# A change to a kernel

A Trainium2 kernel in Tile. Each change is traced through the code before it is run; then its result is given, and at the end why.

## The inputs

From the reference program:

~~~python
D_MODEL = 1024
BATCH = 1
SEQ = 512
DEPTH = 2
GRID_W = 64
CTX_LEN = 256
D_MIX = D_MODEL
N_MIXERS = 4
GROUP_W = D_MIX // N_MIXERS
N_PARTS = 10
D_IN = N_PARTS * GROUP_W
CONV_A_K = 31
DIFF_HEADS = 4
DIFF_DQK = GROUP_W // (2 * DIFF_HEADS)
DIFF_DV = 2 * DIFF_DQK
ROPE_HALF = DIFF_DQK // 2
ROPE_BASE = 10000.0
Q_BLOCK = 128
CHUNK = 128
SG_GROUPS = 4
SG_DIM = GROUP_W // SG_GROUPS
CONV_D_K = 3
D_FF = 4 * D_MODEL
EPS = 1e-6
kernel_name = 'hybrid_parallel_group_dit_block'
_drawn_inputs = setup_inputs
def setup_inputs(seed: int = 0) -> dict:
    key = jax.random.key(seed)
    ks = jax.random.split(key, 32)
    def nrm(k, shape, scale):
        return jax.random.normal(k, shape, jnp.float32) * scale
    def gain(k, shape):
        return 1.0 + nrm(k, shape, 0.05)
    return {
        'x': nrm(ks[0], (BATCH, SEQ, D_MODEL), 1.0),
        'c': nrm(ks[1], (BATCH, D_MODEL), 1.0),
        'ctx': nrm(ks[2], (BATCH, CTX_LEN, D_MODEL), 1.0),
        'c_ctx': nrm(ks[3], (D_MODEL,), 1.0),
        'ada_w': nrm(ks[4], (DEPTH, D_MODEL, 6 * D_MODEL), 0.5 * D_MODEL ** -0.5),
        'ada_b': nrm(ks[5], (DEPTH, 6 * D_MODEL), 0.01),
        'norm1_g': gain(ks[6], (DEPTH, D_MODEL)),
        'norm2_g': gain(ks[7], (DEPTH, D_MODEL)),
        'w_in': nrm(ks[8], (DEPTH, D_MODEL, D_IN), D_MODEL ** -0.5),
        'conv_a_w': nrm(ks[9], (DEPTH, CONV_A_K, GROUP_W), CONV_A_K ** -0.5),
        'conv_a_b': nrm(ks[10], (DEPTH, GROUP_W), 0.01),
        'ln_a_g': gain(ks[11], (DEPTH, GROUP_W)),
        'ln_a_b': nrm(ks[12], (DEPTH, GROUP_W), 0.01),
        'lam_q1': nrm(ks[13], (DEPTH, DIFF_DQK), 0.1),
        'lam_k1': nrm(ks[14], (DEPTH, DIFF_DQK), 0.1),
        'lam_q2': nrm(ks[15], (DEPTH, DIFF_DQK), 0.1),
        'lam_k2': nrm(ks[16], (DEPTH, DIFF_DQK), 0.1),
        'subln_g': gain(ks[17], (DEPTH, DIFF_DV)),
        'sg_ln_g': gain(ks[18], (DEPTH, GROUP_W)),
        'sg_ln_b': nrm(ks[19], (DEPTH, GROUP_W), 0.01),
        'sg_w': nrm(ks[20], (DEPTH, SG_GROUPS, CHUNK, CHUNK), CHUNK ** -0.5),
        'sg_b': gain(ks[21], (DEPTH, SG_GROUPS, CHUNK)),
        'conv_d_w': nrm(ks[22], (DEPTH, CONV_D_K, GROUP_W), CONV_D_K ** -0.5),
        'w_out': nrm(ks[23], (DEPTH, D_MIX, D_MODEL), D_MIX ** -0.5),
        'mlp_w1': nrm(ks[24], (DEPTH, D_MODEL, D_FF), D_MODEL ** -0.5),
        'mlp_w2': nrm(ks[25], (DEPTH, D_FF, D_MODEL), D_FF ** -0.5),
        'final_g': gain(ks[26], (D_MODEL,)),
    }
def setup_inputs(seed=0):
    import zlib
    import numpy as np
    out = dict(_drawn_inputs(seed))
    spreads = {}
    factors = {'conv_a_b': 8.0,
     'ln_a_g': 7.343,
     'ln_a_b': 64.0,
     'lam_q1': 8.0,
     'lam_k1': 27.147,
     'lam_q2': 8.0,
     'lam_k2': 8.0,
     'subln_g': 7.619,
     'sg_ln_g': 8.0,
     'sg_ln_b': 64.0,
     'sg_b': 7.574,
     'norm2_g': 3.571}
    for name, (base, spread) in spreads.items():
        noise = np.random.default_rng([zlib.crc32(name.encode()), seed]).standard_normal(out[name].shape)
        drawn = base * np.exp(spread * noise) if base else spread * noise
        out[name] = __import__('jax').numpy.asarray(drawn.astype(out[name].dtype))
    for name, factor in factors.items():
        out[name] = (out[name] * factor).astype(out[name].dtype)
    return out
~~~

## The kernel

This version passes the check below. Parts that the changes do not touch are left out, as marked.

~~~python
import heapq
import math
from contextlib import ExitStack
import concourse.bass as bass
import concourse.tile as tile
from concourse import mybir
from concourse._compat import with_exitstack
F32 = mybir.dt.float32
F32R = mybir.dt.float32r
BF16 = mybir.dt.bfloat16
AF = mybir.ActivationFunctionType
ALU = mybir.AluOpType
AX = mybir.AxisListType
PSUM = bass.MemoryType.PSUM
D = 1024
NL = 512
NC = 256
NT = NL + NC
DEPTH = 2
EPS = 1e-6
NBUF = 45
NPAD = 5
PADW = 15 + NL + 15 + NC + 15
RESERVE = 2
POOL_TAPS = 12
N_ATT = 12
ADA_GAP = (6000.0, 6000.0, 6000.0)
X_PAD = 3
N_MORE = 4
SPILL = (4, 5, 6)
SAVE_GAP = 4000.0
POOL_K = (1, 3, 5, 7)
RES_MOD = 2
SLACK = 0.0
CTX_LAG = 1
START = (0, "x", 4, 5, 1, "w", "c", 6, 7, 2, 8, 9, 3, 10, 11)
ROW0 = ("vp", "vv", "vp", "vv", "vp", "vv", "vp", "vv")
N_WT = 3
N_RAW, N_ARAW = 2, 3
S_G1, S_G2, S_CAW, S_CAB, S_LAG, S_LAB, S_CDW, S_SUB, S_ADAB = 0, 8, 16, 78, 80, 82, 84, 90, 91
N_SMALL = 91 + 48
GELU_C = 0.044715
GELU_S = math.sqrt(2.0 / math.pi)
SQ_D = 32.0 ** -0.5
K_OUT = [0, 1, 4, 5, 6, 7, 2, 3]
PRIO = {
    "weight_split": 1, "pe_main": 50, "ada_row": 45, "ada_rest": 45,
    "conv_dve": 30, "conv_pool": 30, "conv_norm": 20,
    "ev_aval": 10, "ev_agate": 10, "ev_cg": 10, "ev_xin": 10, "ev_bg": 3, "ev_u": 12, "ev_sv": 12, "ev_v": 8, "ev_qk": 8,
    "attention": 9, "attn_sub": 9, "attn_unit": 8, "attn_pv": 7, "attn_norm": 6,
    "residual": 10, "residual_ap": 14, "split_y": 2, "norm_third": 4, "norm_split": 3, "on_pool": 3, "affine": 3,
    "ev_ff": 10, "two": 14, "final_norm": 3, "group": 1, "ada_start": 2, "ada_turn": 1, "startup": 20, "cond_bcast": 7,
}
HAM_NS, HAM_COLS = 10240 / 3, 3060
class Ev:
    def __init__(self):
        self.t = None
        self.waiting = []
class Plan:
    def __init__(self):
        self.now = 0.0
        self.heap = []
        self.seq = 0
        self.prio = {}
        self.cols = {}
        self.current = 0
        self.asked = {e: [] for e in ("pe", "dve", "act", "pool")}
        self.taken = {e: False for e in self.asked}
        self.serving = {e: False for e in self.asked}
        self.taken["dma"] = False
        self.clock = {"pe": 0.0, "dve": 0.0, "act": 0.0, "pool": 0.0, "dma": 1700.0}
    def spawn(self, gen, at=None, prio=None):
        if gen not in self.prio:
            self.prio[gen] = PRIO.get(gen.__name__, self.current) if prio is None else prio
        self.seq += 1
        heapq.heappush(self.heap, (self.now if at is None else at, self.seq, gen))
    def op(self, eng, ns, lat=70.0):
        t = max(self.now, self.clock[eng]) + ns
        self.clock[eng] = t
        self.taken[eng] = False
        return t + lat
    def pe(self, cols, ns):
        w = int(max(self.now, self.clock["pe"]) / HAM_NS)
        if self.cols.get(w - 1, 0) < HAM_COLS:
            ns *= 2
        self.cols[w] = self.cols.get(w, 0) + cols
        return self.op("pe", ns, 150)
    def turn(self, eng):
        q = self.asked[eng]
        if not q and not self.taken[eng] and self.clock[eng] <= self.now:
            self.taken[eng] = True
            return
        ev = Ev()
        self.seq += 1
        heapq.heappush(q, (self.current, self.seq, ev))
        if not self.serving[eng]:
            self.serving[eng] = True
            self.spawn(self.serve(eng), prio=0)
        yield ev
    def serve(self, eng):
        while self.asked[eng]:
            if self.clock[eng] > self.now:
                yield self.clock[eng]
                continue
            if not self.taken[eng]:
                self.taken[eng] = True
                self.fire(heapq.heappop(self.asked[eng])[2])
            yield self.now
        self.serving[eng] = False
    def fire(self, ev, t=None):
        ev.t = self.now if t is None else max(t, self.now)
        for g in ev.waiting:
            self.spawn(g, ev.t)
        ev.waiting = []
    def run(self):
        while self.heap:
            t, _, g = heapq.heappop(self.heap)
            self.now = max(self.now, t)
            self.current = self.prio[g]
            try:
# ... lines 121 to 125 left out
            if isinstance(r, Ev):
                if r.t is None:
                    r.waiting.append(g)
                else:
                    self.spawn(g, max(r.t, self.now))
            else:
                self.spawn(g, max(r, self.now))
class Res:
    def __init__(self, plan, n, reserve=0, name=""):
        self.plan, self.free, self.reserve, self.name = plan, n, reserve, name
        self.queue = []
    def get(self, n=1, long=False):
        ev = Ev()
        self.queue.append((n, long, ev))
        self.serve()
        return ev
    def serve(self):
        rest = []
        for n, long, ev in self.queue:
            if self.free - n >= (self.reserve if long is True else int(long)):
                self.free -= n
                self.plan.fire(ev)
            else:
                rest.append((n, long, ev))
        self.queue = rest
    def put(self, n=1, at=None):
        def g():
            yield self.plan.now if at is None else at
            self.free += n
            self.serve()
        self.plan.spawn(g())
@with_exitstack
def hybrid_dit_kernel(
# ... lines 159 to 161 left out
    ctxT: bass.AP,
    ccol: bass.AP,
    ada0: bass.AP,
    adaT: bass.AP,
    small: bass.AP,
    fing: bass.AP,
    sgc: bass.AP,
    lamp: bass.AP,
    rope: bass.AP,
    ident: bass.AP,
    w_in: bass.AP,
    wo1: bass.AP,
# ... lines 174 to 177 left out
):
    nc = tc.nc
    P = Plan()
    const = ctx.enter_context(tc.tile_pool(name="const", bufs=1))
    ring = ctx.enter_context(tc.tile_pool(name="ring", bufs=3))
    pool = ctx.enter_context(tc.tile_pool(name="pool", bufs=NBUF))
    tiny = ctx.enter_context(tc.tile_pool(name="tiny", bufs=3))
    psp = ctx.enter_context(tc.tile_pool(name="psp", bufs=2, space=PSUM))
    ps1 = ctx.enter_context(tc.tile_pool(name="ps1", bufs=1, space=PSUM))
# ... lines 187 to 192 left out
    r_ring = Res(P, 3, name="ring")
    r_acc = Res(P, 2, name="acc")
    r_s = Res(P, 2, name="s")
    r_T = Res(P, 1, name="T")
    r_pv = Res(P, 1, name="pv")
    def buf(shape, dt=F32, name="buf"):
        return pool.tile(shape, dt, tag="u", name=name)
    def pad(name, dt=F32):
        return pool.tile([128, PADW], dt, tag="pad", bufs=NPAD, name=name)
    def bits(ap):
        return ap.bitcast(F32)
    def width(ap):
        n = 1
        for d in ap.shape[1:]:
            n *= d
        return n
    def v_tt(out, in0, in1, op):
        yield from P.turn("dve")
        nc.vector.tensor_tensor(out=out, in0=in0, in1=in1, op=op)
        return P.op("dve", 68 + 1.042 * width(out))
    def v_stt(out, in0, s, in1, op0, op1):
        yield from P.turn("dve")
        nc.vector.scalar_tensor_tensor(out=out, in0=in0, scalar=s, in1=in1, op0=op0, op1=op1)
        return P.op("dve", 130 + 1.042 * width(out))
    def v_ts(out, in0, s1, s2, op0, op1=None, psum=False):
        yield from P.turn("dve")
        if op1 is None:
            nc.vector.tensor_scalar(out=out, in0=in0, scalar1=s1, scalar2=None, op0=op0)
        else:
            nc.vector.tensor_scalar(out=out, in0=in0, scalar1=s1, scalar2=s2, op0=op0, op1=op1)
        return P.op("dve", 68 + (1.042 if psum else 0.52) * width(out))
    def v_copy(out, in_):
        yield from P.turn("dve")
        nc.vector.tensor_copy(out, in_)
        return P.op("dve", 68 + 0.52 * width(out))
    def act(out, in_, func, bias=None, scale=1.0, accum=None):
        kw = {}
        ptr = 0
        if bias is not None:
            kw["bias"] = bias
            ptr += 1
        if not isinstance(scale, float):
            ptr += 1
        if accum is not None:
            kw["accum_out"] = accum
            ptr += 1
        yield from P.turn("act")
        nc.scalar.activation(out=out, in_=in_, func=func, scale=scale, **kw)
        return P.op("act", 70 + 0.834 * width(out) + 70 * ptr)
    def a_copy(out, in_):
        yield from P.turn("act")
        nc.scalar.copy(out, in_)
        return P.op("act", (95 if width(out) > 600 else 55) + 0.834 * width(out))
    def p_tt(out, in0, in1, op):
        yield from P.turn("pool")
        nc.gpsimd.tensor_tensor(out=out, in0=in0, in1=in1, op=op)
        return P.op("pool", 100 + 2.16 * width(out) if op != ALU.pow else 300 + 165 * width(out))
    def p_ts(out, in0, s1, s2, op0, op1):
        yield from P.turn("pool")
        nc.gpsimd.tensor_scalar(out=out, in0=in0, scalar1=s1, scalar2=s2, op0=op0, op1=op1)
        return P.op("pool", 100 + 1.1 * width(out))
    def mm(out, lhsT, rhs, start, stop, ns=None):
        yield from P.turn("pe")
        nc.tensor.matmul(out, lhsT, rhs, start=start, stop=stop)
        n = width(out)
        passes = 1 if lhsT.dtype == F32R else 4
        return P.pe(n * passes, ns or max(n, 120) * passes / 2.4 + 2.5)
    def dma(out, in_, eng=None):
        (eng or nc.sync).dma_start(out=out, in_=in_)
        return P.op("dma", max(width(out) * 1.43, 60), 2300)
    id_sb = const.tile([128, 128], F32, name="id_sb")
    few = const.tile([128, 9], F32, name="few")
    ones, halves, mhalf, mean_w = few[:, 0:2], few[:, 2:4], few[:, 4:8], few[:, 8:9]
    fin_sb = const.tile([128, 8], F32, name="fin_sb")
    sc = const.tile([128, 8, 2], F32, name="sc")
    cbt = [const.tile([128, D], F32, name=f"cbt{s}") for s in range(2)]
    sm = [const.tile([128, N_SMALL], F32, name=f"sm{l}") for l in range(DEPTH)]
    md = [const.tile([128, 2, 48], F32, name=f"md{l}") for l in range(DEPTH)]
    gain1 = [const.tile([128, 2, 8], F32, name=f"gain1_{l}") for l in range(DEPTH)]
    gain2 = [const.tile([128, 2, 8], F32, name=f"gain2_{l}") for l in range(DEPTH)]
    fl = [const.tile([128, 6], F32, name=f"fl{l}") for l in range(DEPTH)]
    neglam, subg, lah = ([f[:, a:b] for f in fl] for a, b in ((0, 1), (1, 2), (2, 6)))
    caw = [sm[l][:, S_CAW:S_CAW + 62] for l in range(DEPTH)]
    X = {}
    xev = {}
    dram = ctx.enter_context(tc.tile_pool(name="dram", bufs=1, space=bass.MemoryType.DRAM))
    ysave = dram.tile([128, 8, NT], F32, name="ysave")
    xsave = dram.tile([128, 8, NL], F32, name="xsave")
    qk_dram = {(l, p): dram.tile([2, 3, 128, NT], F32, name=f"qk{l}{p}") for l in range(DEPTH) for p in range(2)}
    ev_cb = Ev()
    xp = {"n": NPAD}
    def x_get(k):
        return r_pad.get() if k >= 8 - xp["n"] else r_buf.get(1, True)
    def x_tile(k):
        return pad(f"x{k}") if k >= 8 - xp["n"] else buf([128, NT], name=f"x{k}")
    def x_put(t=None):
        r_pad.put(xp["n"], t)
        r_buf.put(8 - xp["n"], t)
        xp["n"] = X_PAD
    def cond_bcast():
        for s in range(2):
            for half in range(2):
                yield r_acc.get()
                p_ = acc_tile("acc", "cb")
                for j in range(4):
                    t = yield from mm(p_[:, j * 128:(j + 1) * 128], sc[:, half * 4 + j, s:s + 1].to_broadcast([128, 128]), id_sb,
                           True, True)
                yield t
                t = yield from a_copy(cbt[s][:, half * 512:(half + 1) * 512], p_)
                r_acc.put(1, t)
        P.fire(ev_cb, t)
    k_ev = [Ev() for _ in range(8)]
    k_left = [2] * 8
    def k_ready(k, t):
        k_left[k] -= 1
        if not k_left[k]:
            P.fire(k_ev[k], t)
    def ada_start():
        for b in range(4):
            yield r_acc.get()
            pm = acc_tile("acc", "am")
            for k in range(8):
                while not a0_q:
                    yield a0_ev[0]
                raw, t, n = a0_q[0]
                yield t
                a0_q.pop(0)
                t = yield from mm(pm[0:2, 0:256], sc[:, k, :], raw, k == 0, k == 7)
                r_att.put(n, t)
            P.spawn(ada_turn(b, pm, t))
    a0_q = []
    a0_ev = [Ev()]
    a0_done = Ev()
    def start_load(xl):
        def scale(b):
            for k in range(0, 8, 3):
                n = min(3, 8 - k)
                yield r_att.get()
                raw = buf([128, n, 256], name="a0")
                t = dma(raw, ada0[b, :, k:k + n])
                for j in range(n):
                    a0_q.append((raw[:, j], t, int(j == n - 1)))
                ev, a0_ev[0] = a0_ev[0], Ev()
                P.fire(ev)
        def shift(k):
            yield r_araw.get()
            raw = ring.tile([128, D], F32, tag="raw", bufs=N_RAW + N_ARAW, name="raw")
            P.spawn(row_start(k, raw, dma(raw, adaT[0, k])))
        for what in START:
            if what == "x":
                for k in range(8):
                    P.fire(xl[0][k], dma(X[k][:, 0:NL], xT[:, k]))
            elif what == "c":
                for k in range(8):
                    P.fire(xl[1][k], dma(X[k][:, NL:NT], ctxT[:, k]))
            elif what == "w":
                P.spawn(weight_loader())
                yield P.now + 1.0
            elif what < 4:
                yield from scale(what)
            else:
                yield from shift(what - 4)
        P.fire(a0_done)
    def row_start(k, raw, t):
        yield t
        yield ev_cb
        yield from row_work(0, k, ROW0[k], raw)
        t = yield from v_tt(md[0][:, :, k:k + 1], md[0][:, :, k:k + 1],
                            sm[0][:, S_ADAB + k:S_ADAB + k + 1].unsqueeze(1).to_broadcast([128, 2, 1]), ALU.add)
        k_ready(k, t)
    def ada_turn(b, pm, t):
        yield t
        yield r_buf.get()
        m2 = buf([2, 256], name="m2")
        t = yield from a_copy(m2, pm[0:2, 0:256])
        r_acc.put(1, t)
        yield t
        yield r_T.get()
        tp = acc_tile("T", "mt")
        for j in range(2):
            t = yield from mm(tp[:, 2 * j:2 * j + 2], m2[:, j * 128:(j + 1) * 128], id_sb[0:2, 0:2], True, True)
        r_buf.put(1, t)
        yield t
        v = tp[:, 0:4].rearrange("p (j s) -> p s j", j=2)
        r = 8 + 2 * b
        t = yield from v_tt(md[0][:, :, r:r + 2], v,
                 sm[0][:, S_ADAB + r:S_ADAB + r + 2].unsqueeze(1).to_broadcast([128, 2, 2]), ALU.add)
        r_T.put(1, t)
        t = yield from v_stt(gain1[0][:, :, 2 * b:2 * b + 2], md[0][:, :, r:r + 2], 1.0,
                  sm[0][:, S_G1 + 2 * b:S_G1 + 2 * b + 2].unsqueeze(1).to_broadcast([128, 2, 2]), ALU.add, ALU.mult)
        for j in range(2):
            k_ready(2 * b + j, t)
    nc.vector.memset(mhalf, -0.5)
    nc.scalar.activation(out=ones, in_=mhalf[:, 0:2], func=AF.Tanh)
    nc.scalar.dma_start(out=sc, in_=ccol)
    nc.scalar.dma_start(out=id_sb, in_=ident)
    for l in range(DEPTH):
        nc.scalar.dma_start(out=sm[l], in_=small[l])
    nc.scalar.dma_start(out=fin_sb, in_=fing)
    nc.vector.memset(ones, 1.0)
    nc.vector.memset(mean_w, 1.0 / 256.0)
    nc.vector.memset(halves, 0.0)
    nc.vector.memset(halves[0:64, 0:1], 1.0)
    nc.vector.memset(halves[64:128, 1:2], 1.0)
    def ada_row(l, r, engs, done):
        yield ev_cb
        yield r_araw.get()
        raw = ring.tile([128, D], F32, tag="raw", bufs=N_RAW + N_ARAW, name="raw")
        yield dma(raw, adaT[l, r])
        P.fire(done, (yield from row_work(l, r, engs, raw)))
    def row_work(l, r, engs, raw):
        yield r_buf.get()
        dump = buf([128, D], BF16, name="dump")
        t1 = P.now
        for s, e in enumerate(engs):
            if e == "v":
                yield from P.turn("dve")
                nc.vector.tensor_tensor_reduce(
                    out=dump, in0=raw, in1=cbt[s], op0=ALU.mult, op1=ALU.add, scale=1.0, scalar=0.0,
                    accum_out=md[l][:, s, r:r + 1])
                t = P.op("dve", 1140, 160)
                t1 = max(t1, t)
                yield t
            else:
                t = yield from p_tt(raw, raw, cbt[s], ALU.mult)
                yield t
                t = yield from act(raw, raw, AF.Copy, accum=md[l][:, s, r:r + 1])
                t1 = max(t1, t)
                yield t
        r_araw.put(1, t1)
        r_buf.put(1, t1)
        return t1
    def ada_fin(l, a, b, streams):
        for s in streams:
            yield from v_tt(md[l][:, s, a:b], md[l][:, s, a:b], sm[l][:, S_ADAB + a:S_ADAB + b], ALU.add)
            for p, g, dst in ((1, S_G1, gain1), (4, S_G2, gain2)):
                lo, hi = max(a, 8 * p), min(b, 8 * p + 8)
                if lo < hi:
                    yield from v_stt(dst[l][:, s, lo - 8 * p:hi - 8 * p], md[l][:, s, lo:hi], 1.0,
                          sm[l][:, g + lo - 8 * p:g + hi - 8 * p], ALU.add, ALU.mult)
        return P.clock["dve"] + 70
    def layer_consts(l, lam_sb):
        lam_init = 0.8 - 0.6 * math.exp(-0.3 * l)
        pr = lam_sb[:, DEPTH + l, 0:2]
        yield from v_tt(pr, lam_sb[:, l, 0:4:2], lam_sb[:, l, 1:4:2], ALU.mult)
        sm2 = tiny.tile([128, 2], F32, tag="lsm", bufs=1, name="lsm")
        yield from P.turn("dve")
        nc.vector.tensor_reduce(out=sm2, in_=pr, axis=AX.X, op=ALU.add)
        P.op("dve", 140)
        ex = tiny.tile([128, 2], F32, tag="lex", bufs=1, name="lex")
        yield from act(ex, sm2, AF.Exp)
        yield from v_tt(neglam[l], ex[:, 1:2], ex[:, 0:1], ALU.subtract)
        yield from v_ts(neglam[l], neglam[l], -lam_init, None, ALU.add)
        yield from v_ts(caw[l], sm[l][:, S_CAW:S_CAW + 62], 0.5, None, ALU.mult)
        yield from v_ts(lah[l], sm[l][:, S_LAG:S_LAG + 4], 0.5, None, ALU.mult)
        yield from v_ts(subg[l], sm[l][:, S_SUB:S_SUB + 1], 1.0 - lam_init, None, ALU.mult)
    order = []
    wev = []
    wt_ = {}
    def weight_loader():
        for i in range(len(order)):
            yield r_raw.get()
            raw = ring.tile([128, D], F32, tag="raw", bufs=N_RAW + N_ARAW, name="raw")
            t = dma(raw, order[i])
            P.spawn(weight_split(i, raw, t))
            while i - state["split"] > 1:
                yield state["split_ev"]
            if i == 1:
                yield a0_done
    state = {"split": -1, "split_ev": Ev()}
    split_turn = {}
    def weight_split(i, raw, t):
# ... lines 465 to 468 left out
        wh = ring.tile([128, 8, 128], F32R, tag="wh", name="wh")
        whf = wh.rearrange("p k m -> p (k m)")
        wl = ring.tile([128, 8, 128], F32R, tag="wl", name="wl")
# ... lines 472 to 481 left out
    def chunk():
        i = nxt["i"]
        nxt["i"] += 1
        return i
    def mm3(out, wh, wl, ah, al, start, stop):
        yield from mm(out, wh, ah, start, False)
        yield from mm(out, wh, al, False, False)
        return (yield from mm(out, wl, ah, False, stop))
    class Act:
        def __init__(self):
            self.hi = self.lo = self.made = None
            self.ev = [Ev(), Ev(), Ev()]
        def make(self, name):
            self.hi = buf([128, NT], F32R, name=name + "h")
            self.lo = buf([128, NT], F32R, name=name + "l")
    def thirds(t0, n):
        return range(t0 // 256, (t0 + n) // 256)
    def proj(p_, off, units, acts, t0, n):
        for k, ((wh, wl, j), a) in enumerate(zip(units, acts)):
            for s in thirds(t0, n):
                if a.ev[s].t is None or a.ev[s].t > P.now:
                    yield a.ev[s]
            t = yield from mm3(p_[:, t0 - off:t0 - off + n], wh[:, j], wl[:, j], a.hi[:, t0:t0 + n], a.lo[:, t0:t0 + n],
                    k == 0, k == len(units) - 1)
        return t
    def pair(cs, acts, spans, done):
        ps = []
        for c in cs:
            yield wev[c]
            yield r_s.get()
            ps.append(acc_tile("s", "pair"))
        for t0, n in spans:
            ts = [0.0, 0.0]
# ... lines 515 to 526 left out
    def units_of(i):
        wh, wl = wt_[i]
        return [(wh, wl, j) for j in range(8)]
    def acc_tile(kind, name="acc"):
        if kind == "s":
            return psp.tile([128, 1024], F32, tag="s", name=name)
        if kind == "acc":
            return psp.tile([128, 512], F32, tag="acc", name=name)
        return ps1.tile([128, 512], F32, tag=kind, name=name)
    r_ps = {"s": r_s, "acc": r_acc, "T": r_T, "pv": r_pv}
    def token_rstd(st, nb, scale):
        v = tiny.tile([128, 4], F32, tag="rs", name="rs")
        t = yield from v_ts(v[:, 0:nb], st, scale, EPS, ALU.mult, ALU.add, True)
        yield t
        r = tiny.tile([128, 4], F32, tag="rr", name="rr")
        t = yield from p_tt(r[:, 0:nb], v[:, 0:nb], mhalf[:, 0:nb], ALU.pow)
        yield t
        return r
    def rms_bcast(a, n, scale, kind):
        nb = n // 128
        yield r_T.get()
        st = acc_tile("T", "st")
        for b in range(nb):
            t = yield from mm(st[:, b:b + 1], a[:, b * 128:(b + 1) * 128], ones[:, 0:1], True, True)
        yield t
        r = yield from token_rstd(st[:, 0:nb], nb, scale)
        r_T.put(1)
        yield r_ps[kind].get()
        rb = acc_tile(kind, "rb")
        for b in range(nb):
            t = yield from mm(rb[:, b * 128:(b + 1) * 128], r[:, b:b + 1].to_broadcast([128, 128]), id_sb, True, True)
        yield t
        return rb
    def sum_squares(src, evs, n, eng):
        a = None
        for k, ev in enumerate(evs):
            yield ev
            yield r_buf.get()
            sq = buf([128, n], name="sq")
            t = yield from act(sq, src(k), AF.Square)
            yield t
            if a is None:
                a = sq
            else:
                t = yield from (v_tt if eng == "v" else p_tt)(a, a, sq, ALU.add)
                r_buf.put(1, t)
        yield t
        return a
    def norm_tiles(h, ss, t0, n, s, gain, shift, mod_ev, kind, pool_k=()):
# ... lines 576 to 581 left out
        def tile_done(t):
            left[0] -= 1
            if not left[0]:
                r_buf.put(1, t)
        def make(k):
            if h[k].made is None:
                h[k].made = Ev()
                yield r_buf.get(2, 12)
                h[k].make("h")
                P.fire(h[k].made)
            yield h[k].made
        def on_dve():
            for k in range(8):
                if k not in pool_k:
                    yield mod_ev[k]
                    yield from make(k)
                    yield r_buf.get()
                    u = buf([128, n], name="nu")
                    t = yield from v_stt(u, X[k][:, t0:t0 + n], gain[:, s, k:k + 1], a, ALU.mult, ALU.mult)
                    tile_done(t)
                    P.spawn(norm_split(h[k], u, t0, n, shift[:, s, k:k + 1], t))
                    yield t
        def on_pool():
            for k in pool_k:
                yield mod_ev[k]
                yield from make(k)
                yield r_buf.get()
                u = buf([128, n], name="nu")
                t = yield from p_tt(u, X[k][:, t0:t0 + n], a, ALU.mult)
                tile_done(t)
                P.spawn(affine(k, u, t))
                yield t
        def affine(k, u, t):
            yield t
            t = yield from act(u, u, AF.Identity, bias=shift[:, s, k:k + 1], scale=gain[:, s, k:k + 1])
            yield t
            yield from split(h[k], t0, n, u)
            r_buf.put(1)
        if pool_k:
            P.spawn(on_pool())
        yield from on_dve()
    def norm_split(hk, u, t0, n, sh, t):
        yield t
        t = yield from act(hk.hi[:, t0:t0 + n], u, AF.Identity, bias=sh)
        yield t
        t = yield from v_stt(hk.lo[:, t0:t0 + n], u, sh, bits(hk.hi[:, t0:t0 + n]), ALU.add, ALU.subtract)
        r_buf.put(1, t)
        for q in thirds(t0, n):
            P.fire(hk.ev[q], t)
    def split(a, t0, n, src):
        t = yield from a_copy(a.hi[:, t0:t0 + n], src)
        yield t
        t = yield from v_tt(a.lo[:, t0:t0 + n], src, bits(a.hi[:, t0:t0 + n]), ALU.subtract)
        for q in thirds(t0, n):
            P.fire(a.ev[q], t)
        yield t
    def gelu2(z, n):
        yield r_buf.get()
        sq = buf([128, n], name="gsq")
        t = yield from act(sq, z, AF.Square)
        yield t
        t = yield from v_stt(sq, sq, 1.0 / GELU_C, z, ALU.add, ALU.mult)
        yield t
        t = yield from act(sq, sq, AF.Tanh, scale=GELU_S * GELU_C)
        yield t
        t = yield from v_stt(z, sq, 1.0, z, ALU.add, ALU.mult)
        r_buf.put(1, t)
        yield t
    W_ORDER = [("cm", 0, 0), ("cm", 1, 0), ("cm", 0, 1), ("cm", 1, 1), ("tm", 6, 0), ("cm", 5, 0), ("cm", 5, 1),
               ("tm", 4, 0), ("cm", 2, 0), ("cm", 3, 0), ("cm", 8, 0), ("cm", 9, 0), ("cm", 7, 0),
               ("cm", 8, 1), ("cm", 9, 1), ("cm", 2, 1), ("cm", 3, 1), ("cm", 7, 1)]
    for l in range(DEPTH):
        for kind, part, hf in W_ORDER:
            order.append(w_in[l, part * 2 + hf])
# ... lines 656 to 666 left out
    wev.extend(Ev() for _ in order)
    def free_ring(i):
        wt_.pop(i)
        r_ring.put(1, P.clock["pe"])
    class Layer:
        pass
    def mixers(L):
# ... lines 674 to 696 left out
        alc = {(p, hf): Ev() for p in range(10) for hf in range(2)}
        def ev_aval(hf, p_, t0, n, put=r_acc.put):
            t = yield from a_copy(z[0, hf][:, t0:t0 + n], p_[:, 0:n])
            put(1, t)
            yield t
        def ev_agate(hf, p_, t0, n, put=r_acc.put):
            if t0 == 0:
                yield r_pad.get()
# ... lines 705 to 732 left out
        def conv_dve(hf):
# ... lines 734 to 737 left out
            for j in range(31 - POOL_TAPS):
                w_ = caw[l][:, hf * 31 + j:hf * 31 + j + 1]
                if j == 0:
                    t = yield from v_ts(ca[:, 0:wd], gp[:, 0:wd], w_, sm[l][:, S_CAB + hf:S_CAB + hf + 1], ALU.mult, ALU.add)
                else:
                    t = yield from v_stt(ca[:, 0:wd], gp[:, j:j + wd], w_, ca[:, 0:wd], ALU.mult, ALU.add)
# ... lines 744 to 773 left out
        def conv_norm():
# ... lines 775 to 780 left out
            for t0, n, o in src:
                yield r_pv.get()
                mp = acc_tile("pv", "mean")
                for i in range(2):
                    t = yield from mm(mp[:, 0:n], mean_w.to_broadcast([128, 128]), L.cy[i][:, o:o + n], i == 0, i == 1)
                yield t
                for i in range(2):
# ... lines 788 to 862 left out
        def stacks(pair):
            src = [qk_dram[l, pair][i].bitcast(F32R) for i in range(2)]
            for hs in range(4):
                yield r_buf.get(2)
                st = [buf([96, NT], F32R, name=nm) for nm in ("qs", "ks")]
                for i, w in enumerate((full, NT)):
                    yield from P.turn("pool")
                    nc.gpsimd.dma_start(out=st[i][:, 0:w], in_=src[i][:, 32 * hs:32 * hs + 32, 0:w])
                    t = P.op("pool", 1030, 2900)
                L.stk[pair][hs] = st
                if hs % 2:
                    P.fire(L.stk_ev[pair, hs // 2], t)
        def ev_v(bp, blks, p_):
            if bp == 0:
                yield r_buf.get(2, True)
                L.v = [buf([128, 3, 256], name=f"v{i}") for i in range(2)]
            for i in range(2):
                b = blks[bp + i]
                t = yield from a_copy(L.v[b // 3][:, b % 3], p_[:, i * 256:(i + 1) * 256])
                P.fire(L.v_ev[b], t)
            r_acc.put(1, t)
            yield t
        r_e = Res(P, 3, name="e")
        r_wt = Res(P, N_WT, name="wt")
        def attn_sub(pair, hh, sub, qt, k0, kn, e, su, done):
# ... lines 888 to 895 left out
            mx = tiny.tile([128, 2], F32, tag="mx", name="mx")
# ... lines 897 to 904 left out
        def attn_unit(pair, hh, qt, k0, kn, wt, qi, done):
# ... lines 906 to 908 left out
            su = tiny.tile([128, 4], F32, tag="su", bufs=5, name="su")
# ... lines 910 to 976 left out
        def more_units():
            yield L.w_done
            yield r_buf.get(N_MORE, True)
            r_att.put(N_MORE)
            r_e.put(N_MORE // 2)
            P.fire(L.more_ev)
        def stack_free(done):
            for ev in done:
                yield ev
            r_buf.put(8)
# ... lines 987 to 1036 left out
        def ev_cg(hf, p_, t0, n):
            t = yield from a_copy(z[8, hf][:, t0:t0 + n], p_[:, 0:n])
            r_acc.put(1, t)
            yield t
        def ev_xin(hf, p_, t0, n):
            dx, dc = z[8, hf], L.yf[6 + hf]
            t1 = t0 + n
            t = yield from v_tt(dx[:, t0:t1], p_[:, 0:n], dx[:, t0:t1], ALU.mult)
            r_acc.put(1, t)
            yield t
            w_ = [sm[l][:, S_CDW + hf * 3 + j:S_CDW + hf * 3 + j + 1] for j in range(3)]
            yield from v_ts(dc[:, t0:t1], dx[:, t0:t1], w_[1], None, ALU.mult)
            t = yield from v_stt(dc[:, t0 + 1:t1], dx[:, t0:t1 - 1], w_[0], dc[:, t0 + 1:t1], ALU.mult, ALU.add)
# ... lines 1050 to 1055 left out
        def ev_bg(hf, p_, t0, n):
            yield z["d_ev", hf]
            u = L.yf[6 + hf][:, t0:t0 + n]
            t = yield from v_tt(u, p_[:, 0:n], u, ALU.mult)
            r_acc.put(1, t)
            if t0 + n == full:
                P.fire(L.yf_ev[6 + hf], t)
        def sg_load():
            yield r_buf.get(2, True)
            L.sg = [buf([128, 512], name="sgln"), buf([128, 768], name="sgw")]
            dma(L.sg[0], sgc[l, :, 0:512])
            L.sg_t = dma(L.sg[1], sgc[l, :, 512:1280])
            yield r_buf.get(2, True)
            L.sv = [buf([128, 3, 256], name=f"sv{i}") for i in range(2)]
        def ev_sv(bp, blks, p_):
            yield r_buf.get()
            zc = buf([128, 512], name="zsv")
            t = yield from a_copy(zc, p_[:, 0:512])
            r_acc.put(1, t)
            yield t
            yield from gelu2(zc, 512)
            st = tiny.tile([128, 2, 6], F32, tag="bst", name="bst")
            mv = tiny.tile([128, 2, 2], F32, tag="bmv", name="bmv")
            for i in range(2):
                yield from P.turn("dve")
                nc.vector.bn_stats(out=st[:, i], in_=zc[:, i * 256:(i + 1) * 256])
                P.op("dve", 335)
                yield from P.turn("dve")
                nc.vector.bn_aggr(out=mv[:, i], in_=st[:, i])
                t = P.op("dve", 80)
            yield t
            r = yield from token_rstd(mv[:, :, 1], 2, 0.25)
            t = yield from v_ts(r[:, 0:2], r[:, 0:2], 0.5, None, ALU.mult)
            yield max(t, L.sg_t)
            for i in range(2):
                b = blks[bp + i]
# ... lines 1092 to 1098 left out
        def ev_u(hf, p_, t0, n):
            zu = L.yf[4 + hf][:, t0:t0 + n]
            t = yield from a_copy(zu, p_[:, 0:n])
            r_acc.put(1, t)
            yield t
            yield from gelu2(zu, n)
# ... lines 1105 to 1107 left out
            yield r_s.get()
            sp = acc_tile("s", "sp")
            for b in bs:
                for gi in range(2):
                    g = hf * 2 + gi
                    t = yield from mm(sp[gi * 64:(gi + 1) * 64, b * 128 - t0:(b + 1) * 128 - t0],
                           L.sv[b // 3][:, b % 3, g * 64:(g + 1) * 64], L.sg[1][:, g * 128:(g + 1) * 128], True, True)
            yield t
# ... lines 1116 to 1130 left out
        def before(part, hf):
            if part == 0:
                yield r_buf.get(1, True)
                z[0, hf] = buf([128, NT], name="aval")
            elif part == 8:
                yield r_buf.get(1, True)
                z[8, hf] = buf([128, NT], name="cg")
            elif part == 9:
                yield r_buf.get(1, True)
                L.yf[6 + hf] = buf([128, NT], name="yd")
                z["d_ev", hf] = Ev()
            elif part == 5:
                yield r_buf.get(1, True)
                L.yf[4 + hf] = buf([128, NT], name="yu")
        def first_two():
            cs = [chunk(), chunk()]
            ps = []
            for part in range(2):
                yield from before(part, 0)
                yield r_s.get()
                ps.append(acc_tile("s", "w"))
            for c in cs:
                yield wev[c]
# ... lines 1154 to 1178 left out
        for kind, part, hf in steps:
# ... lines 1180 to 1182 left out
            if kind == "tm":
# ... lines 1184 to 1190 left out
                for bp in range(0, len(blks), 2):
                    yield r_acc.get()
                    p_ = acc_tile("acc", "tm")
                    for i in range(2):
                        b = blks[bp + i]
                        for k in range(8):
# ... lines 1197 to 1203 left out
                            o_ = p_[:, i * 256:(i + 1) * 256]
                            yield from mm(o_, ah, wh, k == 0, False)
                            yield from mm(o_, ah, wl, False, False)
                            t = yield from mm(o_, al, wh, False, k == 7)
                    P.spawn((ev_v if part == 4 else ev_sv)(bp, blks, p_), t)
                for c in ci:
# ... lines 1210 to 1216 left out
            for t0, n in ([(0, NL), (NL, NC)] if part == 3 else segs):
                yield r_acc.get()
                p_ = acc_tile("acc", "w")
                t = yield from proj(p_, t0, units_of(c), h, t0, n)
                fn = {0: ev_aval, 1: ev_agate, 8: ev_cg, 9: ev_xin, 7: ev_bg, 5: ev_u}.get(part)
# ... lines 1222 to 1225 left out
    def split_y(L, k):
# ... lines 1227 to 1229 left out
        if k in SPILL:
            t = dma(ysave[:, k, 0:full], L.yf[k][:, 0:full])
            r_buf.put(1, t)
            yield t
# ... lines 1234 to 1237 left out
            raw = buf([128, full], name="yr")
            yield dma(raw, ysave[:, k, 0:full])
            yield from split(a, 0, full, raw)
            r_buf.put(1)
        elif k < 2:
            yield r_pad.get()
            a.hi = pad("yh", F32R)
# ... lines 1245 to 1254 left out
    def residual(L, p_, off, m, t0, n, part, kind, ev=None):
        s = 1 if t0 >= NL else 0
        yield xev[m]
        yield L.gate_ev[part]
        t = yield from v_stt(X[m][:, t0:t0 + n], p_[:, t0 - off:t0 - off + n], md[L.l][:, s, part * 8 + m:part * 8 + m + 1],
                  X[m][:, t0:t0 + n], ALU.mult, ALU.add)
        if kind:
            r_ps[kind].put(1, t)
        if ev is not None:
            P.fire(ev, t)
        yield t
    def residual_ap(L, p_, off, m, t0, n, part):
        s = 1 if t0 >= NL else 0
        yield L.gate_ev[part]
        yield r_buf.get()
        d = buf([128, n], name="res")
        t = yield from act(d, p_[:, t0 - off:t0 - off + n], AF.Copy, scale=md[L.l][:, s, part * 8 + m:part * 8 + m + 1])
        r_acc.put(1, t)
        yield t
        yield xev[m]
        t = yield from p_tt(X[m][:, t0:t0 + n], X[m][:, t0:t0 + n], d, ALU.add)
        r_buf.put(1, t)
        yield t
    def reload_x(L):
        last = L.last
        for k in range(8):
            if k == 8 - X_PAD:
                for i in range(2):
                    yield L.y[i].ev[0]
            yield x_get(k)
            X[k] = x_tile(k)
            t = dma(X[k][:, 0:NL], xsave[:, k] if last else xT[:, k])
            if not last:
                t = dma(X[k][:, NL:NT], ctxT[:, k])
            P.fire(xev[k], t)
    def save_x(L):
        for a in L.h:
            for ev in a.ev:
                yield ev
        pads = xp["n"]
        xp["n"] = X_PAD
        for k in range(8):
            t = dma(xsave[:, k], X[k][:, 0:NL])
            (r_pad if k >= 8 - pads else r_buf).put(1, t)
            yield P.now + SAVE_GAP
    def out_proj(L):
# ... lines 1301 to 1305 left out
        for m in range(8):
# ... lines 1307 to 1317 left out
            for t0, n in L.segs:
                yield r_acc.get()
                p_ = acc_tile("acc", "wo")
                t = yield from proj(p_, t0, us, [L.y[k] for k in K_OUT[0:6]], t0, n)
                if m % RES_MOD:
                    P.spawn(residual_ap(L, p_, t0, m, t0, n, 2), t)
                else:
                    P.spawn(residual(L, p_, t0, m, t0, n, 2, "acc"), t)
            for c in held:
                free_ring(c)
# ... lines 1328 to 1333 left out
        for s in range(2 if L.last else 3):
# ... lines 1335 to 1337 left out
            for m in range(8):
                yield r_s.get()
                p_ = acc_tile("s", "wo")
                wh, wl = wt_[cs[m // 4]]
                us = [(wh, wl, (m % 4) * 2 + j) for j in range(2)]
# ... lines 1343 to 1347 left out
    def norm_third(L, h, xe, s, gain, shift, mod_ev):
        ss = sum_squares(lambda k: X[k][:, 256 * s:256 * s + 256], [xe[k, s] for k in range(8)], 256, "p")
        yield from norm_tiles(h, ss, 256 * s, 256, 1 if s == 2 else 0, gain, shift, [mod_ev] * 8, "acc", POOL_K)
    def ev_ff(L, f, p_, off, t0, n, kind):
        yield r_buf.get()
        rl = buf([128, n], name="rl")
# ... lines 1354 to 1364 left out
    def mlp(L, nxt_layer):
# ... lines 1366 to 1368 left out
        for g in range(4):
            ff = [Act() for _ in range(8)]
            i = 0
            while i < 8:
                if g == 0 and i == 0:
# ... lines 1374 to 1376 left out
                    yield from pair([chunk(), chunk()], L.h2, [(256 * s, 256) for s in range(ns)],
                                    lambda j, p_, t0, n, kind: ev_ff(L, ff[j], p_, 0, t0, n, kind))
                    i = 2
                    continue
# ... lines 1381 to 1384 left out
                yield r_s.get()
                p_ = acc_tile("s", "w1")
                for t0, n in L.segs:
                    t = yield from proj(p_, 0, units_of(c), L.h2, t0, n)
                P.spawn(ev_ff(L, ff[i], p_, 0, 0, full, "s"), t)
                free_ring(c)
                i += 1
            if g == 3:
                r_buf.put(16, P.clock["pe"])
                L.x3 = {(m, s): Ev() for m in range(8) for s in range(3)}
                for s in range(ns):
# ... lines 1396 to 1399 left out
                    else:
                        P.spawn(final_norm(L, s))
            m = 0
            while m < 8:
                if g == 3 and m == 6:
                    cs = [chunk(), chunk()]
                    for s in range(ns):
                        for j, c in enumerate(cs):
                            if s == 0:
                                yield wev[c]
                            yield r_s.get()
                            p_ = acc_tile("s", "w2")
                            t = yield from proj(p_, 256 * s, units_of(c), ff, 256 * s, 256)
                            P.spawn(residual(L, p_, 256 * s, 6 + j, 256 * s, 256, 5, "s", L.x3[6 + j, s]), t)
                            if s == ns - 1:
                                free_ring(c)
                    break
                c = chunk()
                yield wev[c]
                yield r_s.get()
                p_ = acc_tile("s", "w2")
                for t0, n in L.segs:
                    t = yield from proj(p_, 0, units_of(c), ff, t0, n)
                def two(p_=p_, m=m, g=g):
                    for i, (t0, n) in enumerate(L.segs):
                        lastseg = i == len(L.segs) - 1
                        yield from residual(L, p_, 0, m, t0, n, 5, "s" if lastseg else None)
                        if g == 3:
                            for q in thirds(t0, n):
                                P.fire(L.x3[m, q])
                P.spawn(two(), t)
                free_ring(c)
                m += 1
            r_buf.put(16, P.clock["pe"])
    def final_norm(L, s):
        ss = sum_squares(lambda k: X[k][:, 256 * s:256 * s + 256], [L.x3[k, s] for k in range(8)], 256, "p")
        a = yield from ss
        rb = yield from rms_bcast(a, 256, 1.0 / D, "acc")
        r_buf.put(1)
        for k in range(8):
            yield r_buf.get()
            o_ = buf([128, 256], name="fo")
            t = yield from v_stt(o_, X[k][:, 256 * s:256 * s + 256], fin_sb[:, k:k + 1], rb[:, 0:256], ALU.mult, ALU.mult)
            yield t
            nc.sync.dma_start(out=outT[:, k, 256 * s:256 * s + 256], in_=o_)
            t = P.op("dma", 400, 2000)
            r_buf.put(1, t)
    layers = []
    for l in range(DEPTH):
        L = Layer()
        L.l, L.last = l, l == DEPTH - 1
        L.mod1_ev, L.mod2_ev = Ev(), Ev()
        L.gate_ev = {2: Ev(), 5: Ev()}
        L.h = [Act() for _ in range(8)]
        L.h2 = [Act() for _ in range(8)]
        layers.append(L)
    def startup():
        L = layers[0]
        yield r_buf.get(8 - NPAD + 16)
        yield r_pad.get(NPAD)
        for a in L.h:
            a.make("h")
            a.made = Ev()
            P.fire(a.made)
        xl = [[Ev() for _ in range(8)] for _ in range(2)]
        th = tiny.tile([128, 8, 2], F32, tag="cth", bufs=1, name="cth")
        yield from act(th, sc, AF.Tanh, scale=0.5)
        yield from v_ts(th, th, 0.5, 0.5, ALU.mult, ALU.add)
        t = yield from v_tt(sc, sc, th, ALU.mult)
        for k in range(8):
            X[k] = x_tile(k)
        P.spawn(start_load(xl))
        P.spawn(cond_bcast())
        yield t
        P.spawn(ada_start())
        yield 6000.0
        def group(t0, n, s):
            ss = sum_squares(lambda k: X[k][:, t0:t0 + n], xl[s], n, "v")
            yield from norm_tiles(L.h, ss, t0, n, s, gain1[0], md[0][:, :, 0:8], k_ev, "pv")
            done[s] = True
            if len(done) == 2:
                x_put()
        done = {}
        P.spawn(group(0, NL, 0))
        P.spawn(group(NL, NC, 1))
        yield r_buf.get()
        lam_sb = buf([128, 2 * DEPTH, 4, 32], name="lam")
        yield dma(lam_sb[:, 0:DEPTH], lamp)
        for l in range(DEPTH):
            yield from layer_consts(l, lam_sb)
        r_buf.put(1, P.clock["dve"])
    def ada_rest():
        L0, L1 = layers
        yield L0.h[7].ev[0]
        def rows(l, parts, engs, gap, streams):
            ds = []
            for part in parts:
                for k in range(8):
                    d = Ev()
                    ds.append(d)
                    P.spawn(ada_row(l, part * 8 + k, engs, d))
                    yield P.now + gap
            for d in ds:
                yield d
        yield from rows(0, (2,), "vp", ADA_GAP[0], (0, 1))
        t = yield from ada_fin(0, 16, 24, (0, 1))
        P.fire(L0.gate_ev[2], t)
        yield from rows(0, (3, 4), "vp", ADA_GAP[1], (0, 1))
        t = yield from ada_fin(0, 24, 40, (0, 1))
        P.fire(L0.mod2_ev, t)
        yield from rows(0, (5,), "vp", ADA_GAP[2], (0, 1))
        t = yield from ada_fin(0, 40, 48, (0, 1))
        P.fire(L0.gate_ev[5], t)
        yield L0.h2[0].ev[2]
        yield from rows(1, (0, 1), "vv", 9000.0, (0, 1))
        t = yield from ada_fin(1, 0, 16, (0, 1))
        P.fire(L1.mod1_ev, t)
        yield from rows(1, (2, 3, 4, 5), "v", 6000.0, (0,))
        t = yield from ada_fin(1, 16, 48, (0,))
        P.fire(L1.mod2_ev, t)
        for part in (2, 5):
            P.fire(L1.gate_ev[part], t)
    finished = []
    def pe_main():
        for i, L in enumerate(layers):
            yield from mixers(L)
            yield from out_proj(L)
            yield from mlp(L, layers[i + 1] if i + 1 < DEPTH else None)
        finished.append(1)
    L0 = layers[0]
    P.spawn(startup())
    P.spawn(pe_main(), 1.0)
    P.spawn(ada_rest(), 1.0)
    P.run()
    assert finished, (nxt, [(r.name, r.free, [(q[0], q[1]) for q in r.queue]) for r in
                            (r_buf, r_raw, r_ring, r_acc, r_s, r_T, r_pv)])
def _host(inputs):
    import numpy as np
    f = lambda n: np.asarray(inputs[n])
    L = DEPTH
# ... lines 1540 to 1542 left out
    out["ctxT"] = f("ctx")[0].T.reshape(8, 128, NC).transpose(1, 0, 2)
    out["ccol"] = np.stack([f("c")[0], f("c_ctx")]).reshape(2, 8, 128).transpose(2, 1, 0)
    a0 = f("ada_w")[0, :, D:2 * D].reshape(8, 128, 4, 256).transpose(2, 1, 0, 3)
    out["ada0"] = np.ascontiguousarray(a0)
    out["adaT"] = f("ada_w").transpose(0, 2, 1).reshape(L, 48, 128, D)
    sub = np.concatenate([f("subln_g"), f("subln_g")], axis=1)[:, :, None]
    taps = lambda a, n: a.transpose(0, 2, 1).reshape(L, 2, 128, n).transpose(0, 2, 1, 3).reshape(L, 128, 2 * n)
    out["small"] = np.concatenate(
        [col(f("norm1_g")), col(f("norm2_g")), taps(f("conv_a_w"), 31), col(f("conv_a_b")), col(f("ln_a_g")),
         col(f("ln_a_b")), taps(f("conv_d_w"), 3), sub, col(f("ada_b"))], axis=2)
    out["fing"] = f("final_g").reshape(8, 128).T
    bc = lambda a: np.broadcast_to(a[:, None, :], (L, 128, a.shape[-1]))
    sgw = f("sg_w").transpose(0, 3, 1, 2).reshape(L, 128, 512)
# ... lines 1556 to 1567 left out
    out["rope"] = np.stack([np.cos(ang), sign * np.sin(ang)], axis=1).astype(np.float32)
    out["ident"] = np.eye(128, dtype=np.float32)
    wi = f("w_in").reshape(L, 8, 128, 10, 2, 128).transpose(0, 3, 4, 2, 1, 5).reshape(L, 10, 2, 128, D)
    wt = f("w_in").reshape(L, 2, 4, 128, 10, 256).transpose(0, 4, 1, 3, 2, 5).reshape(L, 10, 2, 128, D)
# ... lines 1572 to 1579 left out
def kernel(**inputs):
# ... lines 1581 to 1586 left out
    for name, a in arrays.items():
        args[name] = nc.dram_tensor(name, a.shape, mybir.dt.from_np(a.dtype), kind="ExternalInput").ap()
    args["outT"] = nc.dram_tensor("outT", (128, 8, NL), F32, kind="ExternalOutput").ap()
# ... lines 1590 to 1595 left out
~~~

## The check

Each version is built for the chip and then run in the instruction-level simulator with its race detector on. The run must end, and the outputs must be finite and agree with the reference within bounds. A version can fail by a data race, a semaphore race, a deadlock, NaN or inf, wrong values, a read of memory that it has not written, or a refusal by the build. The simulator fills memory that was never written with NaN and refuses most reads of bytes that still belong to an earlier tile. Tile gives a tile its slot at its first write; tiles of one tag take their slots in the order in which the code first writes them, while other ready work may be reordered; a deadlock over slots is found when the kernel is built.

## Change 1, to the kernel above

~~~diff
--- before.py
+++ after.py
@@ -33,8 +33,9 @@
 RES_MOD = 2
 SLACK = 0.0
 CTX_LAG = 1
-START = (0, "x", 4, 5, 1, "w", "c", 6, 7, 2, 8, 9, 3, 10, 11)
-ROW0 = ("vp", "vv", "vp", "vv", "vp", "vv", "vp", "vv")
+WARM = 3
+START = (0, "p", "x", 4, 5, 1, "w", "c", 6, 7, 2, 8, 9, 3, 10, 11, "q")
+ROW0 = ("vp",) * 8
 N_WT = 3
 N_RAW, N_ARAW = 2, 3
 S_G1, S_G2, S_CAW, S_CAB, S_LAG, S_LAB, S_CDW, S_SUB, S_ADAB = 0, 8, 16, 78, 80, 82, 84, 90, 91
@@ -49,7 +50,7 @@
     "ev_aval": 10, "ev_agate": 10, "ev_cg": 10, "ev_xin": 10, "ev_bg": 3, "ev_u": 12, "ev_sv": 12, "ev_v": 8, "ev_qk": 8,
     "attention": 9, "attn_sub": 9, "attn_unit": 8, "attn_pv": 7, "attn_norm": 6,
     "residual": 10, "residual_ap": 14, "split_y": 2, "norm_third": 4, "norm_split": 3, "on_pool": 3, "affine": 3,
-    "ev_ff": 10, "two": 14, "final_norm": 3, "group": 1, "ada_start": 2, "ada_turn": 1, "startup": 20, "cond_bcast": 7,
+    "ev_ff": 10, "two": 14, "final_norm": 3, "group": 1, "ada_start": 2, "ada_turn": 1, "startup": 20, "cond_bcast": 7, "row_start": 5, "on_dve": 4,
 }
 HAM_NS, HAM_COLS = 10240 / 3, 3060
 class Ev:
@@ -339,7 +340,12 @@
             raw = ring.tile([128, D], F32, tag="raw", bufs=N_RAW + N_ARAW, name="raw")
             P.spawn(row_start(k, raw, dma(raw, adaT[0, k])))
         for what in START:
-            if what == "x":
+            if what == "p":
+                dma(sm[0], small[0])
+            elif what == "q":
+                dma(sm[1], small[1])
+                dma(fin_sb, fing)
+            elif what == "x":
                 for k in range(8):
                     P.fire(xl[0][k], dma(X[k][:, 0:NL], xT[:, k]))
             elif what == "c":
@@ -384,11 +390,9 @@
             k_ready(2 * b + j, t)
     nc.vector.memset(mhalf, -0.5)
     nc.scalar.activation(out=ones, in_=mhalf[:, 0:2], func=AF.Tanh)
-    nc.scalar.dma_start(out=sc, in_=ccol)
-    nc.scalar.dma_start(out=id_sb, in_=ident)
-    for l in range(DEPTH):
-        nc.scalar.dma_start(out=sm[l], in_=small[l])
-    nc.scalar.dma_start(out=fin_sb, in_=fing)
+    sc_t = dma(sc, ccol)
+    id_t = dma(id_sb, ident)
+    nc.vector.memset(cbt[0][:, 0:512], 0.0)
     nc.vector.memset(ones, 1.0)
     nc.vector.memset(mean_w, 1.0 / 256.0)
     nc.vector.memset(halves, 0.0)
@@ -1455,23 +1459,26 @@
         layers.append(L)
     def startup():
         L = layers[0]
+        xl = [[Ev() for _ in range(8)] for _ in range(2)]
         yield r_buf.get(8 - NPAD + 16)
         yield r_pad.get(NPAD)
+        for k in range(8):
+            X[k] = x_tile(k)
+        P.spawn(start_load(xl))
         for a in L.h:
             a.make("h")
             a.made = Ev()
             P.fire(a.made)
-        xl = [[Ev() for _ in range(8)] for _ in range(2)]
+        for i in range(WARM):
+            yield r_acc.get()
+            r_acc.put(1, (yield from mm(acc_tile("acc", "warm"), cbt[0][:, 0:128], cbt[0][:, 0:512], True, True)))
+        yield sc_t
         th = tiny.tile([128, 8, 2], F32, tag="cth", bufs=1, name="cth")
         yield from act(th, sc, AF.Tanh, scale=0.5)
         yield from v_ts(th, th, 0.5, 0.5, ALU.mult, ALU.add)
         t = yield from v_tt(sc, sc, th, ALU.mult)
-        for k in range(8):
-            X[k] = x_tile(k)
-        P.spawn(start_load(xl))
-        P.spawn(cond_bcast())
-        yield t
-        P.spawn(ada_start())
+        P.spawn(ada_start(), t)
+        P.spawn(cond_bcast(), max(t, id_t))
         yield 6000.0
         def group(t0, n, s):
             ss = sum_squares(lambda k: X[k][:, t0:t0 + n], xl[s], n, "v")
@@ -1485,6 +1492,7 @@
         yield r_buf.get()
         lam_sb = buf([128, 2 * DEPTH, 4, 32], name="lam")
         yield dma(lam_sb[:, 0:DEPTH], lamp)
+        yield a0_done
         for l in range(DEPTH):
             yield from layer_consts(l, lam_sb)
         r_buf.put(1, P.clock["dve"])
~~~

### Trace

1. The diff in order.
   - Constants: `WARM = 3`; `START` gains "p" and "q"; `ROW0` becomes "vp" for all eight rows.
   - `PRIO` gains `row_start` and `on_dve`.
   - `start_load`: "p" loads `sm[0]`; "q" loads `sm[1]` and `fin_sb`.
   - Preamble: the ACT-queue loads go. `sc` and `id_sb` load through `dma` (sync queue), and `cbt[0][:, 0:512]` is zeroed.
   - `startup`: `xl`, `X` and `start_load` move up. Three warm matmuls use PSUM tag "acc" (2 slots). `ada_start` and `cond_bcast` are spawned at times t and max(t, id_t).
   - `layer_consts` now waits for `a0_done`.

2. String entries in `START`. Could "p" reach `elif what < 4`? The new arms test "p" and "q" first, then "x", "c" and "w"; only integers reach the comparison. Entries 0..3 go to `scale`, 4..11 to `shift`.

3. `sm[0]`: is any read issued before its load? The load is issued right after `scale(0)` returns, with no yield between the last a0 push and "p". Its early readers include:
   - `row_start(0..7)` is spawned by entries 4..11, all after "p".
   - `ada_turn(0)` needs eight `a0_q` entries. The last two are pushed in the last trip of `scale(0)` (k=6, n=2), and the fired waiter only enters the heap, so "p" runs first.
   - `layer_consts` follows `a0_done`.

   The reads are issued later in program order, and Tile adds the semaphore wait.

4. `sm[1]` and `fin_sb`. `P.fire(a0_done)` stands after the loop, so after "q". `layer_consts(1)` multiplies `caw[1]` in place and reads `S_LAG` and `S_SUB`; the added `yield a0_done` puts it behind the load. `ada_fin(1, ...)` waits for `L0.h2[0].ev[2]`, much later, and `final_norm` reads `fin_sb` at the very end. Without that new wait this would have been a read of unwritten bytes; the line closes it.

5. `sc` and `id_sb`. Both loads are issued at top level, before `P.run()`. `sc_t` and `id_t` are floats, which `run` treats as times. The tanh, the `v_ts` and the `v_tt` on `sc` are issued before `ada_start` and `cond_bcast` are spawned, so the matmuls see the final `sc`. `id_sb` is first read in `cond_bcast` or `ada_turn`, both later in the program.

6. Warm matmuls. Operands are fp32: lhsT [128,128] and rhs [128,512], both inside the 512 columns that the memset wrote, so no unwritten byte is read. The output is [128,512] fp32 = 2048 bytes, one bank, as the Trainium skill's PSUM page allows. `start=True` clears the written bits and overwrites. Trips: i=0 takes an acc unit and returns it at its end time; i=1 takes the second; i=2 waits for a return if both are out. The tiles are never read; the next "acc" tile in that slot is a PE write with `start=True`, so nothing stale is added. Later `a_copy(cbt[0]...)` overwrites the zeros, ordered behind the warm reads by Tile's WAR tracking. The whole tile is passed as `out`; `id_sb` is already passed whole as a matmul operand and whole tiles are outputs elsewhere, so the form gives no reason for a refusal.

7. `X` before `h`. Could the tag "u" slots be disturbed? `x_tile(k)` uses pads for k >= 3 and "u" for k = 0..2, and `r_buf.get(8 - NPAD + 16)` = 19 units covers 3 + 16. Slots come at first write: a0 loads, then the X loads, then h in `norm_split`. Calling `tile()` in a different order changes no slot. `xl` exists before `start_load(xl)`, and `group` reads `X` after the delay.

8. Deadlock over acc, araw and the sync queue. `shift` for rows 0, 1 and 2 fits the three araw units; row 3 waits until row 0 is done, which needs `ev_cb`, which needs four acc grants in `cond_bcast`. Meanwhile `ada_start` may hold one unit while waiting for `scale(2)`, which stands behind row 3. The other acc unit is returned by `ada_turn` after its copy, so `cond_bcast` proceeds. `ada_turn` waits on r_buf and T, neither of which depends on row 3. On the sync queue, the "q" loads stand behind raw loads that wait for earlier rows; those rows need `sm[0]`, `cbt`, earlier raws and an r_buf unit each. The weight loader stops at i=1 for `a0_done`, which does not wait for any weight beyond that. No cycle.

9. `lam_sb` held across `a0_done`. One r_buf unit stays out longer. Of 45, 19 are startup's and 12 appear assigned to attention by `N_ATT` (those `Res` lines are left out), leaving a margin for row dumps and `m2`. Once `a0_done` fires the unit returns.

10. `ROW0` all "vp". In `row_work`, s=0 uses DVE with `yield t`, then s=1 multiplies raw in place on Pool and accumulates on ACT into `md[0][:, 1, k]`. Every row still writes both streams before `row_start` adds the bias. Raw and `cbt` are in SBUF, legal for Pool; raw goes back at t1, after the ACT op.

11. Delayed `layer_consts(0)`: could a conv read `caw[0]` before it is halved? That would be wrong values, and `lah`, `subg` and `neglam` would be unwritten. `a0_done` comes when row 7's load is issued. A conv needs the gate, which needs matmuls over all eight h, including h[7]: row 7's load (about 2300 ns latency), 1140 ns of DVE, 2300 of Pool, about 1000 of ACT, then the norm, split, last matmuls and gate evictions. That is well over 10 us. Until the halving `layer_consts(0)` needs five small DVE turns and one ACT Exp, at priority 20; conv has 30 on DVE, so it cannot overtake a queued request there. `conv_pool` uses another queue, but it too needs the gate. The bodies of `ev_agate` and `conv_pool` are partly left out; on the printed lines the gap is large, though it rests on the plan's clock rather than on an event.

12. New priorities. `on_dve` is run by `yield from`, so its entry is not looked up; `row_start` at 5 only moves turns. Issue order changes, and Tile derives dependencies from the new order.

13. Weighing. No deterministic fault was met. The riskiest new access is the read of `sm[1]` in `layer_consts`, closed by `yield a0_done`; next is the time gap of step 11, where a loss would give wrong values or an unwritten read. The forecast is that the version passes.

Verdict before the run: it passes the check (chance of passing: 83 in 100).

### Result

The version passed the check.

## Why change 1 passed

A near version read memory that it had not written, or went out of bounds:

~~~text
RuntimeError: Attempt to read data for sbuf tensor sm1_82 (id: 13) accessed memory that's uninitialized
~~~

From that version to this one:

~~~diff
--- before.py
+++ after.py
@@ -1493,4 +1493,5 @@
         lam_sb = buf([128, 2 * DEPTH, 4, 32], name="lam")
         yield dma(lam_sb[:, 0:DEPTH], lamp)
+        yield a0_done
         for l in range(DEPTH):
             yield from layer_consts(l, lam_sb)
~~~

The easiest place to break is the load of `sm[1]`. The passing kernel issued `nc.scalar.dma_start(out=sm[l], in_=small[l])` for both layers at top level, before `P.run()`. The change moves the load of `sm[1]` into the last entry of `START`, "q", which `start_load` reaches only after `shift` for rows 6 and 7 has obtained its `r_araw` units.

`layer_consts(1, ...)` reads `sm[1]` through `v_ts(caw[l], sm[l][:, S_CAW:S_CAW + 62], ...)`. Tile orders a read behind a write that the code has already issued; it cannot order it behind one issued later.

The added `yield a0_done` closes this: `P.fire(a0_done)` stands after the loop over `START`, hence after `dma(sm[1], small[1])`.

The near version lacks only that line, and its message names `sm1_82` as uninitialized. `startup` there went on as soon as `lam_sb` had loaded and issued the reads before the load. The instruction is not named; the first printed read, the one of `caw[1]`, is the likely one. The deciding rule, program order of issue, comes from the code and the message. The pass itself settles nothing about the chip.

The trace in hindsight. Step 4 decided it: it found the read of unwritten bytes and the closing line. Step 11's "it cannot overtake a queued request there" holds: `serve` pops the lowest priority number first, and between two DVE ops in a row `layer_consts` asks for its next turn without a yield. It is not enough, though: while `layer_consts` waits for the ACT turn of its Exp it has no DVE request queued, so a conv request, if pending then, could be granted. The time gap of that step is therefore what protects `caw[0]`. Steps 9 and 11 also rest on left-out lines, as they say. The pass settles the doubts of steps 8, 9 and 11 for this schedule in the simulator.

To carry over. When a load moves from the preamble into a spawned generator, find every reader of that tile in the other generators and check that each is issued after the load, for example because it waits for an event fired after the load is issued or is spawned after it.
